# A change to a kernel

A Trainium2 kernel in Tile for eight cores. Each change is traced through the code before it is run; then its result is given, and at the end why.

## The inputs

From the reference program:

~~~python
D_MODEL = 1024
BATCH = 1
SEQ = 256
DEPTH = 2
GRID_W = 64
N_FOURIER_GROUPS = 4
FOURIER_GROUP_DIM = D_MODEL // 8
FOURIER_WIDTH = N_FOURIER_GROUPS * FOURIER_GROUP_DIM
CHUNK = 128
N_GATE_GROUPS = 4
GATE_GROUP_DIM = D_MODEL // 8
GATE_WIDTH = N_GATE_GROUPS * GATE_GROUP_DIM
AB_IN_WIDTH = FOURIER_WIDTH + 2 * GATE_WIDTH
AB_OUT_WIDTH = FOURIER_WIDTH + GATE_WIDTH
HEAD_DIM = 128
N_HEADS = D_MODEL // HEAD_DIM
N_KV_HEADS = 2
KV_GROUP = N_HEADS // N_KV_HEADS
QKV_WIDTH = (N_HEADS + 2 * N_KV_HEADS) * HEAD_DIM
Q_BLOCK = 128
ROPE_THETA = 10000.0
ROPE_FREQS_PER_AXIS = HEAD_DIM // 4
D_FF = ((8 * D_MODEL // 3 + 255) // 256) * 256
EPS = 1e-6
N_EVEN = (DEPTH + 1) // 2
N_ODD = DEPTH // 2
kernel_name = "hybrid_fourier_gmlp_axial_gqa_macaron_encoder"
_drawn_inputs = setup_float32
def setup_float32(seed: int = 0) -> dict:
    key = jax.random.key(0)
    ks = jax.random.split(key, 24)
    f32 = jnp.float32
    def w(k, shape, fan_in):
        return jax.random.normal(k, shape, f32) * (fan_in ** -0.5)
    def gain(k, shape):
        return 1.0 + 0.02 * jax.random.normal(k, shape, f32)
    return {
        "x": jax.random.normal(ks[0], (BATCH, SEQ, D_MODEL), f32),
        "ffn1_norm": gain(ks[1], (DEPTH, D_MODEL)),
        "ffn1_w_gate": w(ks[2], (DEPTH, D_MODEL, D_FF), D_MODEL),
        "ffn1_w_up": w(ks[3], (DEPTH, D_MODEL, D_FF), D_MODEL),
        "ffn1_w_down": w(ks[4], (DEPTH, D_FF, D_MODEL), D_FF),
        "mix_norm": gain(ks[5], (DEPTH, D_MODEL)),
        "ab_w_in": w(ks[6], (N_EVEN, D_MODEL, AB_IN_WIDTH), D_MODEL),
        "ab_v_norm": gain(ks[7], (N_EVEN, N_GATE_GROUPS, GATE_GROUP_DIM)),
        "ab_w_s": w(ks[8], (N_EVEN, N_GATE_GROUPS, CHUNK, CHUNK), CHUNK),
        "ab_b_s": gain(ks[9], (N_EVEN, N_GATE_GROUPS, CHUNK)),
        "ab_w_out": w(ks[10], (N_EVEN, AB_OUT_WIDTH, D_MODEL), AB_OUT_WIDTH),
        "attn_w_qkv": w(ks[11], (N_ODD, D_MODEL, QKV_WIDTH), D_MODEL),
        "attn_q_norm": gain(ks[12], (N_ODD, HEAD_DIM)),
        "attn_k_norm": gain(ks[13], (N_ODD, HEAD_DIM)),
        "attn_w_o": w(ks[14], (N_ODD, N_HEADS * HEAD_DIM, D_MODEL), N_HEADS * HEAD_DIM),
        "ffn2_norm": gain(ks[15], (DEPTH, D_MODEL)),
        "ffn2_w_gate": w(ks[16], (DEPTH, D_MODEL, D_FF), D_MODEL),
        "ffn2_w_up": w(ks[17], (DEPTH, D_MODEL, D_FF), D_MODEL),
        "ffn2_w_down": w(ks[18], (DEPTH, D_FF, D_MODEL), D_FF),
        "final_norm": gain(ks[19], (D_MODEL,)),
    }
def setup_float32(seed=0):
    import zlib
    import numpy as np
    out = dict(_drawn_inputs(seed))
    spreads = {}
    factors = {'ffn1_norm': 4.815,
     'mix_norm': 3.323,
     'ab_v_norm': 7.763,
     'ab_b_s': 7.877,
     'attn_q_norm': 29.54,
     'attn_k_norm': 25.717,
     'ffn2_norm': 6.114,
     'final_norm': 8.028}
    for name, (base, spread) in spreads.items():
        noise = np.random.default_rng([zlib.crc32(name.encode()), seed]).standard_normal(out[name].shape)
        drawn = base * np.exp(spread * noise) if base else spread * noise
        out[name] = __import__('jax').numpy.asarray(drawn.astype(out[name].dtype))
    for name, factor in factors.items():
        out[name] = (out[name] * factor).astype(out[name].dtype)
    return out
def setup_inputs():
    return {k: jnp.asarray(v).astype(jnp.bfloat16) for k, v in setup_float32(0).items()}
~~~

## The kernel

This version passes the check below.

~~~python
import numpy as np
import ml_dtypes
import concourse.bass as bass
import concourse.tile as tile
from concourse import mybir
ALL = ("core_a", "core_b", "hbm")
BF = mybir.dt.bfloat16
F32 = mybir.dt.float32
I32 = mybir.dt.int32
HF = mybir.dt.float16
ACT = mybir.ActivationFunctionType
ALU = mybir.AluOpType
AX = mybir.AxisListType
ENG = mybir.EngineType
P = 128
D = 1024
KT = 8
HS = 352
NS = 2
T = 256 // NS
TO = T // 8
W = KT * TO
EPS = 1e-6
PS = 1.0 / 64
RS_K, RS_S, RS_A, RS_B, RS_C = 1587601152.0, -4.41, 3.7265551576353593, 5.507511431433243, 4.880844425134606
def input_shard_spec():
    spec = {}
    for f in ("ffn1", "ffn2"):
        spec[f + "_w_gate"] = (None, None, ALL)
        spec[f + "_w_up"] = (None, None, ALL)
        spec[f + "_w_down"] = (None, ALL, None)
    spec["attn_w_o"] = (None, ALL, None)
    return spec
def _tables():
    hf, bf = np.float16, ml_dtypes.bfloat16
    ident = np.eye(P)
    d = np.arange(128)
    ang = 2 * np.pi * np.outer(d, d) / 128
    cd, sd = np.cos(ang) / np.sqrt(128), np.sin(ang) / np.sqrt(128)
    percore = np.zeros((8, P, 128))
    for r in range(8):
        h = r % 2
        percore[r] = np.concatenate([cd[:, h * 64:h * 64 + 64], sd[:, h * 64:h * 64 + 64]], 1)
    s = np.arange(256)
    angs = 2 * np.pi * np.outer(s, s) / 256
    cs, ss = np.cos(angs) / 16, -np.sin(angs) / 16
    sel = np.tile(np.eye(16), (8, 1))
    small = sel
    big = np.concatenate([cs[:128], cs[128:], ss[:128], ss[128:]], 1)
    epsr = np.zeros((P, P), np.float32)
    epsr[0] = np.float32(EPS)
    epsr[0] = epsr[0].astype(bf)
    epsr[1] = np.float32(EPS) - epsr[0]
    identb = np.concatenate([ident, epsr], 1)
    rows, cols = s // 64, s % 64
    inv = 10000.0 ** (-np.arange(32, dtype=np.float32) / 32)
    a = np.concatenate([rows[:, None] * inv[None], cols[:, None] * inv[None]], 1)
    cosr = np.repeat(np.cos(a), 2, 1)
    sinr = np.repeat(np.sin(a), 2, 1) * np.tile([-1.0, 1.0], 64)
    rope = np.concatenate([cosr[:128], cosr[128:], sinr[:128], sinr[128:]], 1)
    return small.astype(hf), big.astype(hf), percore.astype(hf), rope.astype(np.float32), identb.astype(bf)
def kernel(tc, ins, outs):
    nc = tc.nc
    small_np, big_np, percore_np, rope_np, ident_np = _tables()
    small_d = nc.inline_tensor(small_np, name="small_tab")
    big_d = nc.inline_tensor(big_np, name="big_tab")
    percore_d = nc.inline_tensor(percore_np, name="percore_tab")
    rope_d = nc.inline_tensor(rope_np, name="rope_tab")
    ident_d = nc.inline_tensor(ident_np, name="ident_tab")
    pid = nc.sync.partition_id()
    grp = pid // 2
    kv = pid // 4
    dma = nc.sync.dma_start
    adma = nc.scalar.dma_start
    with (
        tc.sbuf_pool(name="const", bufs=1) as cp,
        tc.sbuf_pool(name="wts", bufs=1) as wp,
        tc.sbuf_pool(name="act", bufs=2) as ap,
        tc.sbuf_pool(name="comm", bufs=1) as mp,
        tc.psum_pool(name="ps", bufs=1) as ps,
    ):
        rs_send = [[mp.tile([P, D], HF, name=f"rss{i}_{s}") for s in range(NS)] for i in range(2)] * 3
        rs_recv = [[mp.tile([P, D], HF, name=f"rsr{i}_{s}") for s in range(NS)] for i in range(6)]
        ag_send = [[mp.tile([P, W], HF, name=f"ags{i}_{s}") for s in range(NS)] for i in range(2)] * 3
        ag_recv = [mp.tile([P, NS, 8, KT, TO], HF, name=f"agr{i}") for i in range(5)]
        nr_send = [[mp.tile([P, TO], F32, name=f"nrs{i}_{s}") for s in range(NS)] for i in range(2)] * 3
        nr_recv = [mp.tile([P, NS, 8, TO], F32, name=f"nrr{i}") for i in range(5)]
        nc_send = [[mp.tile([TO, 1], F32, name=f"ncs{i}_{s}") for s in range(NS)] for i in range(2)]
        nc_recv = [[mp.tile([P, 1], F32, name=f"ncr{i}_{s}") for s in range(NS)] for i in range(2)]
        fin_send = [mp.tile([TO, D], HF, name=f"fs{s}") for s in range(NS)]
        fin_recv = [mp.tile([8 * TO, D], HF, name=f"fr{s}") for s in range(NS)]
        fr_send = [mp.tile([TO, 1], F32, name=f"frs{s}") for s in range(NS)]
        fr_recv = [mp.tile([8 * TO, 1], F32, name=f"frr{s}") for s in range(NS)]
        V = nc.vector
        A = nc.scalar
        warmw = cp.tile([P, 256], BF, name="warmw")
        V.memset(warmw[:], 0.0)
        nhalf = cp.tile([P, 1], F32, name="nhalf")
        nc.gpsimd.memset(nhalf[:], -0.5)
        scr = cp.tile([1, 1], F32, name="scr")
        V.memset(scr[:], 0.0)
        xt = [cp.tile([P, D], BF, name=f"xt{c}") for c in range(2)]
        identb = cp.tile([P, 2 * P], BF, name="identb")
        idb = identb[:, 0:P]
        small = cp.tile([P, 16], HF, name="small")
        sel = small[:]
        big = cp.tile([P, 1024], HF, name="big")
        rowg = cp.tile([16, P], BF, name="rowg")
        rowg2 = cp.tile([40, P], BF, name="rowg2")
        xo = cp.tile([NS * TO, D], BF, name="xo")
        dma(out=xt[0][:], in_=ins["x"][0, 0:128, :])
        adma(out=identb[:], in_=ident_d[:, :])
        adma(out=rowg[:], in_=ins["ffn1_norm"].rearrange("l (j p) -> (l j) p", p=P))
        def ffn_tiles(name, l):
            g = wp.tile([P, KT, HS], BF, name=f"{name}g{l}")
            u = wp.tile([P, KT, HS], BF, name=f"{name}u{l}")
            d = wp.tile([P, 3, D], BF, name=f"{name}d{l}")
            V.memset(d[0:32, 2, :], 0.0)
            return g, u, d
        def ffn_pieces(tiles, name, l, hd):
            g, u, d = tiles
            out = []
            for t, n in ((g, "_w_gate"), (u, "_w_up")):
                src = ins[name + n][l].rearrange("(k p) m -> p k m", p=P)
                for k in range(0, KT, 2):
                    out.append((t[:, k:k + 2, :], src[:, k:k + 2, :], 0.55))
            ds_ = ins[name + "_w_down"][l]
            for m in range(2):
                for r in range(0, 128, hd):
                    out.append((d[r:r + hd, m, :], ds_[m * 128 + r:m * 128 + r + hd, :], 0.8 * hd / 128))
            out.append((d[32:128, 2, :], ds_[256:352, :], 0.6))
            return out
        f1l0 = ffn_tiles("ffn1", 0)
        for n, (o, i, _) in enumerate(ffn_pieces(f1l0, "ffn1", 0, 128)):
            if n == 6:
                dma(out=xt[1][:], in_=ins["x"][0, 128:256, :])
            dma(out=o, in_=i)
        dma(out=small[:], in_=small_d[:, :])
        for s in range(NS):
            dma(out=xo[s * TO:(s + 1) * TO, :], in_=ins["x"][0, bass.ds(pid * TO + s * T, TO), :])
        dma(out=rowg2[0:16, :], in_=ins["mix_norm"].rearrange("l (j p) -> (l j) p", p=P))
        dma(out=rowg2[16:32, :], in_=ins["ffn2_norm"].rearrange("l (j p) -> (l j) p", p=P))
        dma(out=rowg2[32:40, :], in_=ins["final_norm"].rearrange("(j p) -> j p", p=P))
        wf = wp.tile([P, KT, 128], BF, name="wf")
        wu = wp.tile([P, KT, 128], BF, name="wu")
        wv = wp.tile([P, KT, 128], BF, name="wv")
        wout = wp.tile([P, D], BF, name="wout")
        wsr = wp.tile([P, P], BF, name="wsr")
        wsT = wp.tile([P, P], HF, name="wsT")
        dmat = wp.tile([P, 128], HF, name="dmat")
        brow = wp.tile([1, P], BF, name="brow")
        vgain = wp.tile([P, P], BF, name="vgain")
        win = ins["ab_w_in"][0].rearrange("(k p) m -> p k m", p=P)
        V.memset(wu[:, :, 0:64], 0.0)
        V.memset(vgain[:, 0:64], 1.0)
        for k in (0, 4):
            dma(out=wv[:, k:k + 4, 64:128], in_=win[:, k:k + 4, bass.ds(pid * 64 + 1024, 64)])
            dma(out=wv[:, k:k + 4, 0:64], in_=win[:, k:k + 4, bass.ds(grp * 128 + 1088 - (pid % 2) * 64, 64)])
            dma(out=wu[:, k:k + 4, 64:128], in_=win[:, k:k + 4, bass.ds(pid * 64 + 512, 64)])
        f2l0 = ffn_tiles("ffn2", 0)
        f1l1 = ffn_tiles("ffn1", 1)
        wkqv = wp.tile([P, KT, 384], BF, name="wkqv")
        wo = wp.tile([P, D], BF, name="wo")
        gqk = cp.tile([P, 2, 128], BF, name="gqk")
        gfin = cp.tile([64, 512], BF, name="gfin")
        rope = wp.tile([P, 2, NS, 128], F32, name="rope")
        wqkv = ins["attn_w_qkv"][0].rearrange("(k p) m -> p k m", p=P)
        queue = [(wf[:, k:k + 4, :], win[:, k:k + 4, bass.ds(grp * 128, 128)], 0.73) for k in (0, 4)]
        queue += [
            (wsr[:], ins["ab_w_s"][0, bass.ds(grp, 1), :, :].rearrange("o p q -> (o p) q"), 0.18),
            (dmat[:], percore_d[bass.ds(pid, 1), :, :].rearrange("o p q -> (o p) q"), 0.18),
            (brow[:], ins["ab_b_s"][0, bass.ds(grp, 1), :], 0.11),
            (vgain[:, 64:128], ins["ab_v_norm"][0].rearrange("g (h d) -> (g h) d", h=2)[bass.ds(pid, 1), :].to_broadcast([P, 64]), 0.11),
            (big[:], big_d[:, :], 0.8),
            (wout[0:64, :], ins["ab_w_out"][0, bass.ds(pid * 64, 64), :], 0.4),
            (wout[64:128, :], ins["ab_w_out"][0, bass.ds(pid * 64 + 512, 64), :], 0.4),
        ]
        queue += ffn_pieces(f2l0, "ffn2", 0, 64)
        queue.append((rope[:].rearrange("p a s b -> p (a s b)"), rope_d[:, :], 0.8))
        for z, n in enumerate(("attn_k_norm", "attn_q_norm")):
            queue.append((gqk[:, z, :], ins[n][:, :].to_broadcast([P, 128]), 0.09))
        queue += ffn_pieces(f1l1, "ffn1", 1, 64)
        for z, off in enumerate((kv * 128 + 1024, pid * 128, kv * 128 + 1280)):
            for k in range(0, KT, 4):
                queue.append((wkqv[:, k:k + 4, z * 128:z * 128 + 128], wqkv[:, k:k + 4, bass.ds(off, 128)], 0.73))
        queue += [(gfin[32 * q:32 * q + 32, :], ins["final_norm"].rearrange("(o f) -> o f", o=2)[q:q + 1, :].to_broadcast([32, 512]), 0.11) for q in range(2)]
        queue += [(wo[r:r + 64, :], ins["attn_w_o"][0][r:r + 64, :], 0.4) for r in (0, 64)]
        queue += ffn_pieces(f1l0, "ffn2", 1, 64)
        f2l1 = f1l0
        def release(us):
            while queue and us > 0:
                o, i, cost = queue.pop(0)
                first = o[0:1]
                while len(first.shape) > 2:
                    first = first[:, 0]
                if cost > 0.1:
                    nc.gpsimd.memset(first[:, 0:1], 0.0)
                dma(out=o, in_=i)
                us -= cost
        ones_d = cp.tile([P, P], BF, name="ones_d")
        nc.vector.memset(ones_d[:], 1.0 / D)
        ones_b = cp.tile([P, P], BF, name="ones_b")
        nc.vector.memset(ones_b[:], 1.0)
        ones_f = cp.tile([P, P], F32, name="ones_f")
        nc.vector.memset(ones_f[:], 1.0)
        epsm = identb[:, P:2 * P]
        mm = nc.tensor.matmul
        tr = nc.tensor.transpose
        prm = ps.tile([P, 512], F32, name="prm", tag="prm")
        pr_ = [prm[:, s * 144:s * 144 + W] for s in range(NS)]
        pm_ = [prm[:, s * 144 + W:s * 144 + W + TO] for s in range(NS)]
        def table(f):
            A.activation(scr[:], scr[:], f)
        def rsqrt(*jobs):
            ch = []
            for out, m, n, p in jobs:
                y, e, q = (ap.tile([P, n], F32, name=f"nw{z}{n}")[0:p, :] for z in "yeq")
                ch.append((out, m, y, e, q))
            for out, m, y, e, q in ch:
                V.tensor_scalar(y.bitcast(I32), m.bitcast(I32), -0.5, RS_K, ALU.mult, ALU.add)
            for out, m, y, e, q in ch:
                V.scalar_tensor_tensor(e, y, RS_S, m, ALU.mult, ALU.mult)
            for out, m, y, e, q in ch:
                V.tensor_tensor(e, e, y, ALU.mult)
            for out, m, y, e, q in ch:
                V.scalar_tensor_tensor(q, e, RS_A, e, ALU.add, ALU.mult)
            for out, m, y, e, q in ch:
                V.scalar_tensor_tensor(q, q, RS_B, e, ALU.add, ALU.mult)
            for out, m, y, e, q in ch:
                V.scalar_tensor_tensor(out, q, RS_C, y, ALU.add, ALU.mult)
        ident16 = cp.tile([P, P], HF, name="ident16")
        identf = cp.tile([P, P], F32, name="identf")
        gcol = cp.tile([P, 64], F32, name="gcol")
        h0 = cp.tile([P, KT, 256], HF, name="h0")
        rr0 = cp.tile([P, 256], F32, name="rr0")
        x = [cp.tile([P, W], F32, name=f"x{s}") for s in range(NS)]
        xh = cp.tile([P, KT, 32], HF, name="xh")
        V.memset(xh[:], 0.0)
        sel32 = cp.tile([P, 32], HF, name="sel32")
        V.memset(sel32[:], 0.0)
        fsr = cp.tile([64, 512], HF, name="fsr")
        cgs = cp.tile([P, NS, 2, 128], F32, name="cgs")
        sgs = cp.tile([P, NS, 2, 128], F32, name="sgs")
        def gain(idx):
            return gcol[:, idx * 8:(idx + 1) * 8]
        GI = {"ffn1": 0, "mix": 2, "ffn2": 4, "final": 6}
        def v3(t):
            return t.rearrange("p (j t) -> p j t", j=KT)
        nsem = NS * 18 + 11
        shared = [t[:] for l in rs_recv for t in l] + [t[:] for t in ag_recv + [nr_recv[i] for i in (1, 2, 4)] + nc_recv[0] + nc_recv[1] + fin_recv + fr_recv]
        with (
            tc.collective(replica_groups=[list(range(8))], shared_outs=shared, sems=nsem) as cc,
            tc.manual_schedule(engines={ENG.PE, ENG.Activation, ENG.DVE, ENG.Pool}),
        ):
            sems = list(cc.sems)
            def a2a(dst, src):
                sem = sems.pop()
                inc = cc.remote_dma_broadcast_einops(dst, src, remote_sem=sem, rearrange="R (S p) f -> S (R p) f")
                cc.wait_inc(sem, inc, acquire=[dst])
            def gather(dst, src, pat="R p f -> S p R f"):
                sem = sems.pop()
                inc = cc.remote_dma_broadcast_einops(dst, src, remote_sem=sem, repeat=pat)
                cc.wait_inc(sem, inc, acquire=[dst])
            def h_of(i, s, k):
                return h0[:, k, s * T:(s + 1) * T] if i is None else ag_recv[i][:, s, :, k, :]
            def r_of(i, s, n):
                r = rr0[:, s * T:(s + 1) * T] if i is None else nr_recv[i][:, s].rearrange("p r t -> p (r t)")
                return r.unsqueeze(1).to_broadcast([P, n, T])
            def proj(i, s, dst, w):
                vw = dst if i is None else dst.rearrange("p (r t) -> p r t", r=8)
                for k in range(KT):
                    mm(vw, lhsT=w(k), rhs=h_of(i, s, k), start=k == 0, stop=k == KT - 1)
            st = {}
            HALF = ((0, 1), (1, 0), (3, 1), (4, 0), (5, 1))
            HALF_AG = ((1, 0), (4, 0), (0, 1), (3, 1))
            MC = (0, 128, 224)
            REL = {(i, s): (0, 0, 0) for i in range(6) for s in range(NS)}
            REL[0, 0] = (2.0, 1.2, 0)
            REL[0, 1] = (0.9, 0, 3.2)
            REL[1, 0] = (0.5, 0.0, 3.0)
            REL[1, 1] = (0, 1.6, 0.5)
            REL[2, 0] = (1.65, 0.55, 0)
            REL[2, 1] = (1.65, 0.55, 0)
            REL[3, 0] = (1.65, 0.55, 0)
            REL[3, 1] = (0.6, 0, 9.5)
            REL[4, 1] = (0, 0, 9.0)
            def bank(tag, shape, dt=F32):
                return ps.tile([P] + shape, dt, name="b_" + tag, tag=tag)
            def warm(tag, n):
                t = bank(tag, [256])
                for _ in range(n):
                    mm(t[:], lhsT=warmw[:, 0:128], rhs=warmw[:], start=True, stop=True)
            def start_t(c):
                tp = [bank("pd0", [4, 128], BF)[:], prm[:, 0:256].bitcast(BF).rearrange("p (k t) -> p k t", k=4)]
                if c == 0:
                    gp = bank("pd2", [64], BF)
                    tr(gp[:, 0:16], rowg[:], identb[0:16, 0:16])
                    V.tensor_copy(gcol[:, 0:16], gp[:, 0:16])
                for k in range(KT):
                    tr(tp[k // 4][:, k % 4, :], xt[c][:, k * 128:(k + 1) * 128], idb)
                st["tp", c] = tp
            def start_sq(c):
                ssq = ap.tile([P, 1], F32, name="ssq")
                junk = ap.tile([P, D], HF, name="junk", bufs=1)
                A.activation(junk[:], xt[c][:], ACT.Square, accum_out=ssq[:])
                st["ssq", c] = ssq
            def start_h(c):
                cols = slice(c * 128, (c + 1) * 128)
                for b in range(2 - (c == 0)):
                    V.tensor_tensor(h0[:, 4 * b:4 * b + 4, cols], st["tp", c][b],
                                    gain(0)[:, 4 * b:4 * b + 4].unsqueeze(2).to_broadcast([P, 4, 128]), ALU.mult)
                if c == 0:
                    for k in range(4):
                        A.activation(h0[:, 4 + k, cols], st["tp", c][1][:, k, :], ACT.Copy, scale=gcol[:, 4 + k:5 + k])
            def start_n(c):
                ms = ap.tile([P, 1], F32, name="ms0")
                nc.gpsimd.tensor_scalar(ms[:], st["ssq", c][:], 1.0 / D, EPS, ALU.mult, ALU.add)
                rstd = ap.tile([P, 1], F32, name="rstd0")
                nc.gpsimd.tensor_tensor(rstd[:], ms[:], nhalf[:], ALU.pow)
                dg = ap.tile([P, P], F32, name="dg")
                nc.gpsimd.tensor_scalar(dg[:], identf[:], rstd[:], None, ALU.mult)
                st["dg", c] = dg
            def start_r(c, tag):
                rb = bank(tag, [P])
                mm(rb[:], lhsT=ones_f[:], rhs=st["dg", c][:], start=True, stop=True)
                A.copy(rr0[:, c * 128:(c + 1) * 128], rb[:])
            def ffn_first(w, gidx):
                start_sq(0)
                V.tensor_copy(identf[:], idb)
                start_t(0)
                warm("puA", 6)
                start_h(0)
                start_n(0)
                pg = [bank(t, [T]) for t in ("pgA", "pgB", "pd1")]
                pu = [bank(t, [T]) for t in ("puA", "puB", "pd2")]
                for pp, wt in ((pg, w[0]), (pu, w[1])):
                    for k in range(KT):
                        if k == 4:
                            if wt is w[0]:
                                start_r(0, "pd0")
                            else:
                                start_t(1)
                        for m in range(3):
                            mm(pp[m][:], lhsT=wt[:, k, MC[m]:MC[m] + 128], rhs=h_of(None, 0, k), start=k == 0, stop=k == KT - 1)
                r = rr0[:, 0:T]
                tg, sg, s2 = (ap.tile([P, 3, T], F32, name=n) for n in ("tg", "sg", "s2"))
                a = ap.tile([P, 3, T], HF, name="a")
                start_sq(1)
                for m in range(3):
                    V.tensor_tensor(tg[:, m, :], pg[m][:], r, ALU.mult)
                    A.activation(sg[:, m, :], tg[:, m, :], ACT.Silu)
                start_h(1)
                start_n(1)
                for m in range(3):
                    V.tensor_tensor(s2[:, m, :], sg[:, m, :], r, ALU.mult)
                for m in range(3):
                    V.scalar_tensor_tensor(a[:, m, :], pu[m][:], PS, s2[:, m, :], ALU.mult, ALU.mult)
                st["a", 0] = a
                gate(1, None, w, "A")
                start_r(1, "puA")
                down(0, 0, w)
                gate(1, None, w, "B")
                gate_act(1, None)
                late_consts()
                ffn_tail(0, 1, None, w, (lambda: reduce_x(0, 0, 0.5), lambda: reduce_h(0, 0, gidx), lambda: reduce_r(0, 0)))
                return lambda: reduce_x(0, 1, 0.5), lambda: reduce_h(0, 1, gidx), lambda: reduce_r(0, 1)
            def gate(s, hi, w, part):
                lo, n = (0, 2) if part == "A" else (2, 1)
                pg = bank("pg" + part, [n, T])
                for m in range(n):
                    c = MC[lo + m]
                    proj(hi, s, pg[:, m, :], lambda k: w[0][:, k, c:c + 128])
                st["pg", s, part] = pg
            def gate_act(s, hi):
                t = ap.tile([P, 3, T], F32, name="tg")
                sg = ap.tile([P, 3, T], F32, name="sg")
                s2 = ap.tile([P, 3, T], F32, name="s2")
                parts = (("A", 0, 2), ("B", 2, 1))
                for p, lo, n in parts:
                    V.tensor_tensor(t[:, lo:lo + n, :], st["pg", s, p][:], r_of(hi, s, n), ALU.mult)
                    A.activation(sg[:, lo:lo + n, :], t[:, lo:lo + n, :], ACT.Silu)
                for p, lo, n in parts:
                    V.tensor_tensor(s2[:, lo:lo + n, :], sg[:, lo:lo + n, :], r_of(hi, s, n), ALU.mult)
                st["s2", s] = s2
                st["a", s] = ap.tile([P, 3, T], HF, name="a")
            def up(s, hi, w, m):
                if m != 1:
                    st["pu", s, m] = bank("puA" if m == 0 else "puB", [2 - m // 2, T])
                pu = st["pu", s, 0][:, m, :] if m < 2 else st["pu", s, 2][:, 0, :]
                c = MC[m]
                proj(hi, s, pu, lambda k: w[1][:, k, c:c + 128])
            def up_act(s, m, n):
                V.scalar_tensor_tensor(st["a", s][:, m:m + n, :], st["pu", s, m][:], PS, st["s2", s][:, m:m + n, :], ALU.mult, ALU.mult)
            def send(i, s, terms, scale=None, mid=None):
                out = rs_send[i][s]
                half = (i, s) in HALF
                cuts = [(c, 256) for c in range(0, D, 256)] if half else [(0, 384), (384, 384), (768, 256)]
                tags = ("pd0", "pd1", "pd2", "pgA" if i in (1, 4) else "puA")
                pds = [bank(tags[b], [n]) for b, (c, n) in enumerate(cuts)]
                last = len(terms) - 1
                for zs in ((range(last), (last,)) if last else ((0,),)):
                    for b, (c, n) in enumerate(cuts):
                        for z in zs:
                            mm(pds[b][:], lhsT=terms[z][0], rhs=terms[z][1][:, c:c + n], start=z == 0, stop=z == last)
                for b, (c, n) in enumerate(cuts):
                    o = out[:, c:c + n]
                    if b % 2:
                        if scale is None:
                            V.tensor_copy(o, pds[b][:])
                        else:
                            V.tensor_scalar(o, pds[b][:], scale, None, ALU.mult)
                    elif scale is None:
                        A.copy(o, pds[b][:])
                    else:
                        A.activation(o, pds[b][:], ACT.Copy, scale=scale)
                    if half and b % 2:
                        c = b // 2 * 512
                        a2a(rs_recv[i][s][:, c:c + 512], out[:, c:c + 512])
                    if b == 1 and mid is not None:
                        mid()
                if i in (1, 4) and s == 1:
                    return
                if not half:
                    a2a(rs_recv[i][s][:], out[:])
                release(REL[i, s][0])
            def down(i, s, w):
                send(i, s, [(st["a", s][:, m, :], w[2][:, m, :]) for m in range(3)])
            def reduce_x(i, s, scale):
                for j in range(KT):
                    mm(pr_[s][:, j * TO:(j + 1) * TO], lhsT=rs_recv[i][s][:, j * 128:(j + 1) * 128], rhs=sel, start=True, stop=True)
                V.scalar_tensor_tensor(x[s][:], pr_[s], scale / PS, x[s][:], ALU.mult, ALU.add)
                sq = ap.tile([P, W], BF, name="sq")
                A.activation(sq[:], x[s][:], ACT.Square)
                st["sq", s] = sq
            def reduce_h(i, s, gidx):
                xg = ag_send[i][s] if i < 5 else ap.tile([P, W], HF, name="xgf")
                n = 2 if (i, s) in HALF_AG else 1
                w = KT // n
                for k in range(0, KT, w):
                    V.tensor_tensor(v3(xg[:])[:, k:k + w], v3(x[s][:])[:, k:k + w], gain(gidx)[:, k:k + w].unsqueeze(2).to_broadcast([P, w, TO]), ALU.mult)
                    if i < 5:
                        gather(ag_recv[i][:, s, :, k:k + w].rearrange("p r k t -> p r (k t)"), xg[:, k * TO:(k + w) * TO])
                if i < 5:
                    release(REL[i, s][1])
                st["xg", s] = xg
            def reduce_r(i, s, tag=None):
                sq = st["sq", s]
                if i in (0, 3):
                    pm = pm_[s][0:TO, 0:1]
                    mm(pm, lhsT=epsm[:, 0:TO], rhs=ones_b[:, 0:1], start=True, stop=False)
                    for j in range(KT):
                        mm(pm, lhsT=sq[:, j * TO:(j + 1) * TO], rhs=ones_d[:, 0:1], start=False, stop=j == KT - 1)
                    r = nc_send[i // 3][s]
                    V.tensor_copy(r[:], pm)
                    gather(nc_recv[i // 3][s][:], r[:], "R p f -> S (R p) f")
                else:
                    pm = pm_[s] if tag is None else bank(tag, [TO])[:]
                    mm(pm, lhsT=epsm, rhs=ones_b[:, 0:TO], start=True, stop=False)
                    for j in range(KT):
                        mm(pm, lhsT=ones_d[:], rhs=sq[:, j * TO:(j + 1) * TO], start=False, stop=j == KT - 1)
                    r = nr_send[i][s]
                    rsqrt((r[:], pm, TO, P))
                    gather(nr_recv[i][:, s], r[:])
                release(REL[i, s][2])
            def nop():
                pass
            def ffn_tail(i, s, hi, w, cbs):
                fx, fh, fr = cbs
                up(s, hi, w, 0)
                fx()
                if s == 1 and i in (0, 3):
                    table(ACT.Exp if i else ACT.Gelu_apprx_tanh)
                up(s, hi, w, 1)
                up_act(s, 0, 2)
                fh()
                up(s, hi, w, 2)
                up_act(s, 2, 1)
                if i < 5 or s == 0:
                    fr()
                down(i, s, w)
            def ffn(i, hi, w, gidx, prev):
                def red(s):
                    return lambda: reduce_x(i, s, 0.5), lambda: reduce_h(i, s, gidx), lambda: reduce_r(i, s)
                for s in range(NS):
                    gate(s, hi, w, "A")
                    gate(s, hi, w, "B")
                    gate_act(s, hi)
                    ffn_tail(i, s, hi, w, prev if s == 0 else red(0))
                return red(1)
            def both(i, gidx):
                reduce_x(i, 0, 1.0)
                reduce_h(i, 0, gidx)
                a2a(rs_recv[i][1][:], rs_send[i][1][:])
                release(REL[i, 1][0])
                table(ACT.Silu)
                warm("puA", 3)
                reduce_r(i, 0, tag="pd1")
                warm("puA", 5)
                def fr():
                    reduce_r(i, 1)
                    if i == 4:
                        V.tensor_scalar(xh[:, :, 0:TO], v3(x[1][:]), 2 * PS, None, ALU.mult)
                return lambda: reduce_x(i, 1, 1.0), lambda: reduce_h(i, 1, gidx), fr
            def rpow(i, s):
                rcs = ap.tile([P, 1], F32, name="rcs")
                st["rcs", s] = rcs
                nc.gpsimd.tensor_tensor(rcs[:], nc_recv[i // 3][s][:], nhalf[:], ALU.pow)
            def token_cols(i, s):
                hc = ap.tile([P, KT, T], HF, name="hc")
                for k in (0, 4):
                    V.tensor_copy(hc[:, k:k + 4, :].rearrange("p k (r t) -> p r k t", r=8), ag_recv[i][:, s, :, k:k + 4, :])
                return hc
            def fourier(i, hi, gidx, prev):
                fx, fh, fr = prev
                zf = cp.tile([P, 256], HF, name="zf")
                u = cp.tile([P, 256], HF, name="ufm")
                G = cp.tile([P, 256], HF, name="G")
                ysb, vns = [], []
                def proj_z(s):
                    pz = bank("pgB", [T])
                    proj(hi, s, pz[:], lambda k: wf[:, k, :])
                    A.copy(zf[:, s * T:(s + 1) * T], pz[:])
                def proj_v(s):
                    hc = st["hc", s]
                    pv = bank("pgA", [T])
                    for k in range(KT):
                        mm(pv[:], lhsT=hc[:, k, :], rhs=wv[:, k, :], start=k == 0, stop=k == KT - 1)
                    st["pv", s] = pv
                def proj_u(s):
                    pu = bank("pgB", [T])
                    for k in range(KT):
                        mm(pu[:], lhsT=st["hc", s][:, k, :], rhs=wu[:, k, :], start=k == 0, stop=k == KT - 1)
                    st["pu", s] = pu
                def act_v(s):
                    v = ap.tile([P, 128], F32, name="vgel")
                    A.activation(v[:], st["pv", s][:], ACT.Gelu_apprx_tanh, scale=st["rcs", s][:])
                    ssv = ap.tile([P, 1], F32, name="ssv")
                    jv = ap.tile([P, 128], BF, name="jv")
                    A.activation(jv[:], v[:], ACT.Square, accum_out=ssv[:])
                    st["v", s] = (v, ssv)
                def norm_v(s):
                    v, ssv = st["v", s]
                    vr = ap.tile([P, 1], F32, name="vr")
                    nc.gpsimd.tensor_scalar(vr[:], ssv[:], 1.0 / 128, EPS, ALU.mult, ALU.add)
                    nc.gpsimd.tensor_tensor(vr[:], vr[:], nhalf[:], ALU.pow)
                    st["vr", s] = vr
                def part_n(s):
                    vn = ap.tile([P, 128], HF, name="vn")
                    V.scalar_tensor_tensor(vn[:], st["v", s][0][:], st["vr", s][:], vgain[:], ALU.mult, ALU.mult)
                    vns.append(vn)
                def act_u(s):
                    ut = ap.tile([P, 128], HF, name="ut")
                    A.activation(ut[:], st["pu", s][:], ACT.Gelu_apprx_tanh, scale=st["rcs", s][:])
                    st["ut", s] = ut
                def turn_u(s):
                    p = prm[:, 320:384].bitcast(HF) if s else bank("pd2", [128], HF)[:]
                    tr(p, st["ut", s][:], ident16[:])
                    V.tensor_copy(u[:, s * T:(s + 1) * T], p)
                def part_y(s):
                    py = bank("pd1", [128])
                    mm(py[:], lhsT=zf[:, s * T:(s + 1) * T], rhs=dmat[:], start=True, stop=True)
                    y = ap.tile([P, 128], HF, name="y")
                    V.tensor_scalar(y[:], py[:], st["rcs", s][:], None, ALU.mult)
                    ysb.append(y)
                def part3(s):
                    cols = slice(s * T, (s + 1) * T)
                    psx = bank("puB", [128])
                    mm(psx[:], lhsT=ones_b[0:1, :], rhs=brow[:], start=True, stop=False)
                    mm(psx[:], lhsT=vns[s][:], rhs=wsT[:], start=False, stop=True)
                    V.scalar_tensor_tensor(G[64:128, cols], psx[64:128, :], PS, u[64:128, cols], ALU.mult, ALU.mult)
                st["hc", 0] = token_cols(hi, 0)
                rpow(hi, 0)
                proj_z(0)
                proj_v(0)
                act_v(0)
                fourier_consts()
                fx()
                proj_u(0)
                fh()
                part_y(0)
                warm("puA", 2)
                fr()
                act_u(0)
                norm_v(0)
                turn_u(0)
                pf = bank("pd0", [256])
                def part_f(c):
                    mm(pf[0:64, :], lhsT=ysb[c][:, 0:64], rhs=big[:, c * 256:c * 256 + 256], start=c == 0, stop=False)
                    mm(pf[0:64, :], lhsT=ysb[c][:, 64:128], rhs=big[:, 512 + c * 256:768 + c * 256], start=False, stop=c == 1)
                part_f(0)
                st["hc", 1] = token_cols(hi, 1)
                part_n(0)
                rpow(hi, 1)
                proj_z(1)
                proj_v(1)
                part_y(1)
                part3(0)
                act_v(1)
                part_f(1)
                proj_u(1)
                V.tensor_scalar(G[0:64, :], pf[0:64, :], PS, None, ALU.mult)
                norm_v(1)
                act_u(1)
                part_n(1)
                send(i, 0, [(G[:, 0:T], wout[:])], mid=lambda: turn_u(1))
                warm("puA", 1)
                part3(1)
                warm("puA", 1)
                send(i, 1, [(G[:, T:2 * T], wout[:])])
                return both(i, gidx)
            def attention(i, hi, gidx, prev):
                fx, fh, fr = prev
                kT = cp.tile([P, 256], HF, name="kT")
                qT = cp.tile([P, 256], HF, name="qT")
                vsb, rqs = [], []
                sc = 128 ** -0.5
                def part_v(s):
                    pv = bank("puB", [128])
                    proj(hi, s, pv[:], lambda k: wkqv[:, k, 256:384])
                    vT = ap.tile([P, 128], HF, name="vT")
                    A.copy(vT[:], pv[:])
                    st["vT", s] = vT
                    st["ss", s] = ap.tile([P, 2], F32, name="ss")
                def part_kq(s, z):
                    pp = bank(("pgA", "pgB")[z], [128])
                    for k in range(KT):
                        mm(pp[:], lhsT=st["hc", s][:, k, :], rhs=wkqv[:, k, z * 128:z * 128 + 128], start=k == 0, stop=k == KT - 1)
                    f = ap.tile([P, 128], F32, name=f"kq{z}") if s == 0 else pp
                    if s == 0:
                        A.copy(f[:], pp[:])
                    j = ap.tile([P, 128], BF, name="jkq")
                    A.activation(j[:], f[:], ACT.Square, accum_out=st["ss", s][:, z:z + 1])
                    st["kq", s, z] = f
                def rope_of(s, zs):
                    for z in zs:
                        f = st["kq", s, z]
                        t1 = ap.tile([P, 128], F32, name="t1")
                        t2 = ap.tile([P, 128], F32, name="t2")
                        o = ap.tile([P, 128], (F32, HF)[z], name=f"ro{z}")
                        fv, tv, gv = (t.rearrange("p (f two) -> p f two", two=2) for t in (f[:], t2[:], sgs[:, s, z, :]))
                        V.tensor_tensor(t1[:], f[:], cgs[:, s, z, :], ALU.mult)
                        for b in range(2):
                            V.tensor_tensor(tv[:, :, b], fv[:, :, 1 - b], gv[:, :, b], ALU.mult)
                        V.tensor_tensor(o[:], t1[:], t2[:], ALU.add)
                        st["ro", s, z] = o
                def epsn(s):
                    ee = ap.tile([P, 1], F32, name="ee")
                    nc.gpsimd.tensor_scalar(ee[:], nc_recv[hi // 3][s][:], EPS, None, ALU.mult)
                    rpow(hi, s)
                    st["ee", s] = ee
                def tok_v(s):
                    pv = bank("puA", [128], HF)
                    tr(pv[:], st["vT", s][:], ident16[:])
                    v = ap.tile([P, 128], HF, name="v")
                    A.activation(v[:], pv[:], ACT.Copy, scale=st["rcs", s][:])
                    vsb.append(v)
                def norm(s, z):
                    r = ap.tile([P, 1], F32, name=f"rkq{z}")
                    nc.gpsimd.tensor_scalar(r[:], st["ss", s][:, z:z + 1], 1.0 / 128, st["ee", s][:], ALU.mult, ALU.add)
                    nc.gpsimd.tensor_tensor(r[:], r[:], nhalf[:], ALU.pow)
                    if z == 0:
                        k16 = ap.tile([P, 128], HF, name="k16")
                        A.activation(k16[:], st["ro", s, 0][:], ACT.Copy, scale=r[:])
                        st["ro", s, 0] = k16
                    else:
                        rq = ap.tile([P, 1], F32, name="rq")
                        nc.gpsimd.tensor_scalar(rq[:], r[:], sc, None, ALU.mult)
                        rqs.append(rq)
                def norm2(s):
                    r = ap.tile([P, 2], F32, name="rkq2")
                    nc.gpsimd.tensor_scalar(r[:], st["ss", s][:], 1.0 / 128, st["ee", s][:], ALU.mult, ALU.add)
                    nc.gpsimd.tensor_tensor(r[:], r[:], nhalf[:].to_broadcast([P, 2]), ALU.pow)
                    k16 = ap.tile([P, 128], HF, name="k16")
                    A.activation(k16[:], st["ro", s, 0][:], ACT.Copy, scale=r[:, 0:1])
                    st["ro", s, 0] = k16
                    rq = ap.tile([P, 1], F32, name="rq")
                    nc.gpsimd.tensor_scalar(rq[:], r[:, 1:2], sc, None, ALU.mult)
                    rqs.append(rq)
                def turn(s, z):
                    p = bank(("pd2", "pd1")[z], [128], HF)
                    tr(p[:], st["ro", s, z][:], ident16[:])
                    o = (kT, qT)[z][:, s * T:(s + 1) * T]
                    if (s, z) == (0, 1):
                        A.copy(o, p[:])
                    else:
                        V.tensor_copy(o, p[:])
                st["hc", 0] = token_cols(hi, 0)
                epsn(0)
                part_v(0)
                part_kq(0, 0)
                part_kq(0, 1)
                fx()
                fh()
                rope_of(0, (0,))
                warm("pd0", 2)
                norm2(0)
                fr()
                tok_v(0)
                epsn(1)
                st["hc", 1] = token_cols(hi, 1)
                rope_of(0, (1,))
                warm("pd0", 4)
                part_v(1)
                part_kq(1, 0)
                part_kq(1, 1)
                rope_of(1, (0,))
                turn(0, 0)
                turn(0, 1)
                norm(1, 0)
                norm(1, 1)
                rope_of(1, (1,))
                warm("pd0", 7)
                turn(1, 0)
                turn(1, 1)
                release(7.0)
                oT = cp.tile([P, 256], HF, name="oT")
                psc, es_, e_, ptss = [], [], [], []
                for c in range(2):
                    p = bank(("pgA", "pgB")[c], [256])
                    mm(p[:], lhsT=qT[:, c * 128:(c + 1) * 128], rhs=kT[:], start=True, stop=True)
                    psc.append(p)
                tok_v(1)
                for c in range(2):
                    rq = rqs[c]
                    mx = ap.tile([P, 1], F32, name="mx")
                    V.tensor_reduce(mx[:], psc[c][:], AX.X, ALU.max)
                    V.scalar_tensor_tensor(mx[:], mx[:], -1.0, rq[:], ALU.mult, ALU.mult)
                    e = ap.tile([P, 256], HF, name="e")
                    es = ap.tile([P, 1], F32, name="es")
                    A.activation(e[:], psc[c][:], ACT.Exp, bias=mx[:], scale=rq[:], accum_out=es[:])
                    e_.append(e)
                    es_.append(es)
                warm("pd0", 7)
                def turn_e(c):
                    pt = bank(("puA", "puB")[c], [256], HF)
                    for z in range(2):
                        tr(pt[:, z * 128:(z + 1) * 128], e_[c][:, z * 128:(z + 1) * 128], ident16[:])
                    pts = ap.tile([P, 256], HF, name="pts")
                    if c == 0:
                        V.tensor_copy(pts[:], pt[:])
                    else:
                        A.copy(pts[:], pt[:])
                    ptss.append(pts)
                def pv_of(c):
                    po = bank(("pgA", "pgB")[c], [128])
                    for z in range(2):
                        mm(po[:], lhsT=vsb[z][:], rhs=ptss[c][:, z * 128:(z + 1) * 128], start=z == 0, stop=z == 1)
                    V.tensor_scalar(oT[:, c * 128:(c + 1) * 128], po[:], PS, None, ALU.mult)
                turn_e(0)
                V.reciprocal(es_[0][:], es_[0][:])
                pv_of(0)
                turn_e(1)
                V.reciprocal(es_[1][:], es_[1][:])
                warm("pd0", 1)
                send(i, 0, [(oT[:, 0:T], wo[:])], scale=es_[0][:])
                pv_of(1)
                send(i, 1, [(oT[:, T:2 * T], wo[:])], scale=es_[1][:])
                return both(i, gidx)
            def late_consts():
                V.tensor_copy(ident16[:], idb)
                V.tensor_copy(sel32[:, 0:16], sel)
                gp = bank("pd1", [64], BF)
                tr(gp[:, 0:40], rowg2[:], identb[0:40, 0:40])
                V.tensor_copy(gcol[:, 16:56], gp[:, 0:40])
                xp = bank("pd2", [KT, NS * TO], BF)
                for k in range(KT):
                    tr(xp[:, k, :], xo[:, k * 128:(k + 1) * 128], identb[0:NS * TO, 0:NS * TO])
                for s in range(NS):
                    V.tensor_copy(v3(x[s][:]), xp[:, :, s * TO:(s + 1) * TO])
            def fourier_consts():
                wsp = bank("puA", [P], BF)
                tr(wsp[:], wsr[:], idb)
                V.tensor_copy(wsT[:], wsp[:])
            def attn_consts():
                for z in range(2):
                    g = gqk[:, z, :].unsqueeze(1).to_broadcast([P, NS, 128])
                    gv = gqk[:, z, :].rearrange("p (f two) -> p f two", two=2)
                    nc.gpsimd.tensor_tensor(cgs[:, :, z, :], rope[:, 0], g, ALU.mult)
                    for b in range(2):
                        o, i = (t.rearrange("p s (f two) -> p s f two", two=2)[:, :, :, b] for t in (sgs[:, :, z, :], rope[:, 1]))
                        nc.gpsimd.tensor_tensor(o, i, gv[:, :, 1 - b].unsqueeze(1).to_broadcast([P, NS, 64]), ALU.mult)
            table(ACT.Silu)
            warm("puA", 14)
            prev = ffn_first(f1l0, GI["mix"])
            prev = fourier(1, 0, GI["ffn2"], prev)
            prev = ffn(2, 1, f2l0, GI["ffn1"] + 1, prev)
            attn_consts()
            prev = ffn(3, 2, f1l1, GI["mix"] + 1, prev)
            prev = attention(4, 3, GI["ffn2"] + 1, prev)
            ffn(5, 4, f2l1, GI["final"], prev)
            yo = [cp.tile([P, D], BF, name=f"yo{s}") for s in range(NS)]
            def final_r(s):
                pm = bank(("pd0", "pd1")[s], [1])
                mm(pm[0:TO, :], lhsT=epsm[:, 0:TO], rhs=ones_b[:, 0:1], start=True, stop=False)
                for j in range(KT):
                    mm(pm[0:TO, :], lhsT=st["sq", s][:, j * TO:(j + 1) * TO], rhs=ones_d[:, 0:1], start=False, stop=j == KT - 1)
                m = ap.tile([TO, 1], F32, name="mfin")
                A.copy(m[:], pm[0:TO, :])
                nc.gpsimd.tensor_tensor(fr_send[s][:], m[:], nhalf[0:TO, :], ALU.pow)
            def scale_out(s, c, n, eng):
                o, i = yo[s][:, c:c + n], fin_recv[s][:, c:c + n]
                if eng is V:
                    V.tensor_scalar(o, i, fr_recv[s][:], None, ALU.mult)
                else:
                    A.activation(o, i, ACT.Copy, scale=fr_recv[s][:])
                (dma if eng is V else adma)(out=outs[0][0, s * T:(s + 1) * T, c:c + n], in_=o)
            pat = "R p f -> S (R p) f"
            prow = bank("puB", [512])
            for q in range(2):
                mm(prow[32 * q:32 * q + 32, :], lhsT=warmw[:, 0:32], rhs=wo[:, 0:512], start=True, stop=False)
            for j in range(KT):
                q, c = j // 4, j % 4 * 128
                mm(prow[32 * q:32 * q + 32, c:c + 128], lhsT=xh[:, j, :], rhs=ident16[:], start=False, stop=False)
            py = [bank(t, [512], HF) for t in ("pgA", "pgB")]
            for j in range(KT):
                c = j % 4 * 128
                tr(py[j // 4][0:TO, c:c + 128], st["xg", 0][:, j * TO:(j + 1) * TO], ident16[:])
            V.tensor_copy(fin_send[0][:, 0:512], py[0][0:TO, :])
            A.copy(fin_send[0][:, 512:1024], py[1][0:TO, :])
            gather(fin_recv[0][:], fin_send[0][:], pat)
            final_r(0)
            gather(fr_recv[0][:], fr_send[0][:], pat)
            warm("pd2", 4)
            reduce_x(5, 1, 0.5)
            for q in range(2):
                mm(prow[32 * q:32 * q + 32, :], lhsT=sel32[:], rhs=rs_recv[5][1][:, q * 512:(q + 1) * 512], start=False, stop=True)
            final_r(1)
            V.scalar_tensor_tensor(fsr[:], prow[0:64, :], 0.5 / PS, gfin[:], ALU.mult, ALU.mult)
            for q in range(2):
                gather(fin_recv[1][:, q * 512:(q + 1) * 512], fsr[32 * q:32 * q + TO, :], pat)
            gather(fr_recv[1][:], fr_send[1][:], pat)
            scale_out(0, 0, 768, V)
            scale_out(0, 768, 256, A)
            scale_out(1, 0, 640, V)
            scale_out(1, 640, 384, A)
~~~

## The check

Each version is built for the chip and then run in the instruction-level simulator with its race detector on. The run must end, and the outputs must be finite and agree with the reference within bounds. A version can fail by a data race, a semaphore race, a deadlock, NaN or inf, wrong values, a read of memory that it has not written, or a refusal by the build. The simulator fills memory that was never written with NaN and refuses most reads of bytes that still belong to an earlier tile. Tile gives a tile its slot at its first write; tiles of one tag take their slots in the order in which the code first writes them, while other ready work may be reordered; a deadlock over slots is found when the kernel is built.

## Change 1, to the kernel above

~~~diff
--- before.py
+++ after.py
@@ -175,17 +175,17 @@
             (wout[0:64, :], ins["ab_w_out"][0, bass.ds(pid * 64, 64), :], 0.4),
             (wout[64:128, :], ins["ab_w_out"][0, bass.ds(pid * 64 + 512, 64), :], 0.4),
         ]
-        queue += ffn_pieces(f2l0, "ffn2", 0, 64)
+        queue += ffn_pieces(f2l0, "ffn2", 0, 128)
         queue.append((rope[:].rearrange("p a s b -> p (a s b)"), rope_d[:, :], 0.8))
         for z, n in enumerate(("attn_k_norm", "attn_q_norm")):
             queue.append((gqk[:, z, :], ins[n][:, :].to_broadcast([P, 128]), 0.09))
-        queue += ffn_pieces(f1l1, "ffn1", 1, 64)
+        queue += ffn_pieces(f1l1, "ffn1", 1, 128)
         for z, off in enumerate((kv * 128 + 1024, pid * 128, kv * 128 + 1280)):
             for k in range(0, KT, 4):
                 queue.append((wkqv[:, k:k + 4, z * 128:z * 128 + 128], wqkv[:, k:k + 4, bass.ds(off, 128)], 0.73))
         queue += [(gfin[32 * q:32 * q + 32, :], ins["final_norm"].rearrange("(o f) -> o f", o=2)[q:q + 1, :].to_broadcast([32, 512]), 0.11) for q in range(2)]
         queue += [(wo[r:r + 64, :], ins["attn_w_o"][0][r:r + 64, :], 0.4) for r in (0, 64)]
-        queue += ffn_pieces(f1l0, "ffn2", 1, 64)
+        queue += ffn_pieces(f1l0, "ffn2", 1, 128)
         f2l1 = f1l0
         def release(us):
             while queue and us > 0:
@@ -277,13 +277,12 @@
             REL = {(i, s): (0, 0, 0) for i in range(6) for s in range(NS)}
             REL[0, 0] = (2.0, 1.2, 0)
             REL[0, 1] = (0.9, 0, 3.2)
-            REL[1, 0] = (0.5, 0.0, 3.0)
+            REL[1, 0] = (0.5, 0.0, 2.0)
             REL[1, 1] = (0, 1.6, 0.5)
             REL[2, 0] = (1.65, 0.55, 0)
             REL[2, 1] = (1.65, 0.55, 0)
             REL[3, 0] = (1.65, 0.55, 0)
-            REL[3, 1] = (0.6, 0, 9.5)
-            REL[4, 1] = (0, 0, 9.0)
+            REL[3, 1] = (0.6, 0, 3.0)
             def bank(tag, shape, dt=F32):
                 return ps.tile([P] + shape, dt, name="b_" + tag, tag=tag)
             def warm(tag, n):
~~~

### Trace

1. The diff in order:
   - Three `ffn_pieces` calls in `queue` (f2l0, f1l1, f1l0 with ffn2 layer 1) take `hd` 64 → 128. Rows r:r+hd of tile `d` now come in 2 entries of 0.8 instead of 4 of 0.4, so each set has 11 entries instead of 13.
   - `REL[1, 0]` third value 3.0 → 2.0.
   - `REL[3, 1]` third value 9.5 → 3.0.
   - `REL[4, 1]` is removed and falls back to (0, 0, 0).
   - No tag, bank or semaphore changes.

2. Shape of the larger piece. With hd = 128, `range(0, 128, 128)` gives r = 0: destination `d[0:128, m, :]`, source rows m*128 .. m*128+127. `f1l0` already loads with this shape. Both sides are [128, 1024] and the bytes covered are the same. Legal.

3. Does every queued load still get issued before its reader? `release` pops while `us > 0`, so the budgets must be run. New queue numbering:
   - 1-2 wf (0.73 each), 3 wsr 0.18, 4 dmat 0.18, 5 brow 0.11, 6 vgain 0.11, 7 big 0.8, 8-9 wout 0.4
   - 10-17 f2l0 gate/up 0.55, 18-19 down 0.8, 20 down tail 0.6
   - 21 rope 0.8, 22-23 gqk 0.09
   - 24-31 f1l1 gate/up 0.55, 32-33 0.8, 34 0.6
   - 35-40 wkqv 0.73 each, two per z, 41-42 gfin, 43-44 wo, 45-55 ffn2 layer 1.

4. First budgets. down(0,0) has 2.0: 1.27, 0.54, 0.36, 0.18, 0.07, -0.04, through 6. reduce_h(0,0) has 1.2: 7, 8; in doubles 1.2-0.8 is 0.3999999999999999, so it ends just below zero at 8. down(0,1) has 0.9: 9, 10. reduce_r(0,1) has 3.2: six of 0.55, through 16. send(1,0) has 0.5: 17. The fourier operands wf, wsr, dmat, brow, vgain, big and wout were all popped before their reads.

5. `both(1)` calls reduce_r(1,0) with 2.0: 18, 19, 20 (1.2, 0.4, -0.2). f2l0 is complete before ffn(2). The lowered budget costs nothing for this set, though rope now waits.

6. ffn(2). reduce_h(1,1) has 1.6: 21, 22, 23, 24, 25 (0.8, 0.71, 0.62, 0.07, -0.48). reduce_r(1,1) has 0.5: 26. down(2,0) has 1.65: 27, 28, 29. The rounding matters here: 1.65 is slightly below its decimal and 0.55 slightly above, so three subtractions end at about -2e-16 and the loop stops at 29. reduce_h(2,0) has 0.55: 30, exactly 0, stop. down(2,1) has 1.65: 31, 32, 33 (1.1, 0.3, -0.5). Rope and gqk (21-23) precede `attn_consts()`.

7. ffn(3). Gate/up 24-31 are all issued. Is `d[32:128, 2, :]` (34) late? In `ffn_tail`, `fh()` runs before `down`; reduce_h(2,1) has 0.55 and pops 34. down(3,0) then reads it. Closed by that order.

8. wkqv. down(3,0) has 1.65: 35, 36, 37 (0.92, 0.19, -0.54). reduce_h(3,0) has 0.55: 38. down(3,1) has 0.6: 39. Entry 40, `wkqv[:, 4:8, 256:384]`, remains queued as `attention` begins.

9. Does anything pop 40 before its reader? `attention` runs `token_cols`, `epsn(0)`, then `part_v(0)`: `proj(hi, s, pv[:], lambda k: wkqv[:, k, 256:384])` for k = 0..7. The next releases sit in `fh()` (REL[3,1][1] = 0) and `fr()` (3.0), both after `part_v(0)`. For k = 4..7 the matmul reads 128 columns that no DMA or memset has written. The `wkqv` tile has no initial memset, and the Pool memset for entry 40 is itself inside the later pop.

10. Cross-check with the old queue: REL[1,0] = 3.0 took four 0.4 entries, 0.6 and rope. ffn(2) then finished all 13 entries of f1l1 in down(2,1), where 1.65 - 1.6 still left 0.05 for the 0.6 piece. Then 0.55, 1.65, 0.55, 0.6 popped 1 + 3 + 1 + 1 = 6 wkqv entries, exactly the six needed. The new schedule is one short.

11. The remainder. reduce_r(3,1) with 3.0 pops 40-47, and `release(7.0)` pops 48-55: five of 0.55, then 0.8, 0.8, 0.6. The queue empties before send(4,0) and ffn(5), so dropping `REL[4, 1]` loses nothing. The ffn2 pieces follow f1l0's last reads in program order.

12. Weighing. The missing load is fixed by trace order and does not depend on timing: a later DMA cannot feed an earlier matmul. The first fault to expect is `part_v(0)` reading never-written `wkqv` bytes at k = 4. NaN in later values would be only the consequence of that read. Forecast: failure by a read of unwritten memory.

Verdict before the run: it reads memory that it has not written, or goes out of bounds (chance of passing: 3 in 100).

### Result

The version read memory that it had not written, or went out of bounds.

~~~text
concourse.bass_interp.WorkerFailure: Worker process crashed during simulation: 2 (exit code 1), 3 (exit code 1), 4 (exit code 1), 5 (exit code 1), 6 (exit code 1), 7 (exit code 1), 8 (exit code 1)
Worker 2 raised RuntimeError: Attempt to read data for sbuf tensor wkqv_225 (id: 82) accessed memory that's uninitialized
(The other workers' errors are in this exception's `raised`, and on stderr.)
~~~

## Trying a fix

Step 9 found this fault: worker 2's message names `wkqv_225`, the `wkqv` tile whose last entry, 40, is unissued at `part_v(0)`. The repair must issue it earlier. `down(3,1)` is the last release before `attention`, and 0.6 < 0.73 stops it at entry 39, so its budget has to exceed 0.73.

~~~diff
--- before.py
+++ after.py
@@ -283,5 +283,5 @@
             REL[2, 1] = (1.65, 0.55, 0)
             REL[3, 0] = (1.65, 0.55, 0)
-            REL[3, 1] = (0.6, 0, 3.0)
+            REL[3, 1] = (0.8, 0, 3.0)
             def bank(tag, shape, dt=F32):
                 return ps.tile([P] + shape, dt, name="b_" + tag, tag=tag)
~~~

With 0.8, `down(3,1)` pops entry 39, keeps 0.07 and pops 40, so all of `wkqv` is issued before `part_v(0)`. Then 3.0 pops 41 to 48, including both halves of `wo`, and `release(7.0)` empties the queue with 49 to 55, costing 4.4. These overwrite `f1l0` only after its readers and before ffn(5). No tile, tag or semaphore is added. A second fault hidden by the first is the remaining small risk. Chance of passing: 94 in 100.

The patched version passed the check.

The pass confirms that issuing both `z = 2` halves of `wkqv` before `part_v(0)` removes the refusal, and that no second fault was hidden behind it for this check; the patched version was not run on a chip. The patch cures the fault: the matmuls of `part_v(0)` now have a traced load to wait for. It keeps every hunk of the change. Entry 40 goes back to `down(3,1)`, where the original issued its last `wkqv` load, and entry 48 moves from `release(7.0)` to the pops of the 3.0. The try's "its budget has to exceed 0.73" is too strict: with a small budget as `REL[3, 0]`'s third value, `reduce_r(3,0)` would pop 39 and the old 0.6 would then pop 40 (not run).

## Why change 1 failed

The rule is the check's: most reads of memory never written are refused, and this matmul's read of `wkqv` is one of them. A tile dependency can only order a matmul after a load that was traced before it. The old budgets issued all six `wkqv` loads before `attention`, and nothing else guarded the tile.

A chip would be harmed too: the program puts the load after the matmul, so `part_v(0)` would use leftover SBUF bytes.

The trace in hindsight. The forecast was right. Step 9 decided it, on the count of step 8.

Step 10 has a slip: the old 3.0 "took four 0.4 entries, 0.6 and rope". In doubles the budget after rope stays a rounding error above zero, so one `gqk` entry goes too. The step's end still holds: the 1.6 then pops the other `gqk` entry and three 0.55 pieces, and the six `wkqv` loads are issued in time.

Step 11's remainder was not exercised by the failing run. The patched version passed with `REL[4, 1]` still absent, its later pops shifted by one entry: 3.0 takes 41 to 48 and `release(7.0)` takes 49 to 55.

To carry over. When loads are issued from a budgeted queue and entry sizes or budgets change, rerun every pop in double arithmetic and compare the last entry issued with each tile's first reader, column ranges included.
